# A change to a kernel

A Trainium2 kernel in raw Bass. Each change is traced through the code before it is run; then its result is given, and at the end why.

## The inputs

From the reference program:

~~~python
D_MODEL = 2048
BATCH = 1
SEQ = 512
DEPTH = 2
PLE_DIM = 256
HEAD_DIM = 128
NSA_HEADS = D_MODEL // 256
NSA_KV_GROUPS = 2
NSA_HPG = NSA_HEADS // NSA_KV_GROUPS
NSA_WIDTH = NSA_HEADS * HEAD_DIM
KV_W = NSA_KV_GROUPS * HEAD_DIM
CMP_LEN = 32
CMP_STRIDE = 16
SEL_BLOCK = 64
SEL_TOPK = 16
WINDOW = 512
Q_BLOCK = 128
HG_HEADS = D_MODEL // 256
HG_DK = 128
HG_DV = 128
HG_WIDTH = HG_HEADS * HG_DV
HG_CHUNK = 64
CONV_CH = D_MODEL
CONV_K = 31
N_EVEN = (DEPTH + 1) // 2
N_ODD = DEPTH // 2
DEEPNORM_ALPHA = (2.0 * DEPTH) ** 0.25
DEEPNORM_BETA = (8.0 * DEPTH) ** -0.25
LN_EPS = 1e-5
EVEN_SPLITS = (NSA_WIDTH, KV_W, KV_W, KV_W, KV_W, KV_W, KV_W, NSA_HEADS * 3, NSA_WIDTH,
               HG_HEADS * HG_DK, HG_HEADS * HG_DK, HG_WIDTH, HG_WIDTH)
EVEN_IN = sum(EVEN_SPLITS)
kernel_name = "hybrid_nsa_hgrn2_conformer_deepnorm"
_drawn_inputs = setup_inputs
def setup_inputs(seed: int = 0) -> dict:
    key = jax.random.key(seed)
    ks = jax.random.split(key, 24)
    def nrm(k, shape, scale):
        return jax.random.normal(k, shape, jnp.float32) * scale
    cw = CMP_LEN * HEAD_DIM
    return {
        'x': nrm(ks[0], (BATCH, SEQ, D_MODEL), 1.0),
        'p': nrm(ks[1], (DEPTH, BATCH, SEQ, PLE_DIM), 1.0),
        'ev_w_in': nrm(ks[2], (N_EVEN, D_MODEL, EVEN_IN), D_MODEL ** -0.5),
        'ev_cmp_pe_k': nrm(ks[3], (N_EVEN, CMP_LEN, HEAD_DIM), 0.1),
        'ev_cmp_w1_k': nrm(ks[4], (N_EVEN, cw, HEAD_DIM), cw ** -0.5),
        'ev_cmp_w2_k': nrm(ks[5], (N_EVEN, HEAD_DIM, HEAD_DIM), HEAD_DIM ** -0.5),
        'ev_cmp_pe_v': nrm(ks[6], (N_EVEN, CMP_LEN, HEAD_DIM), 0.1),
        'ev_cmp_w1_v': nrm(ks[7], (N_EVEN, cw, HEAD_DIM), cw ** -0.5),
        'ev_cmp_w2_v': nrm(ks[8], (N_EVEN, HEAD_DIM, HEAD_DIM), HEAD_DIM ** -0.5),
        'ev_hg_norm': 1.0 + nrm(ks[9], (N_EVEN, HG_WIDTH), 0.1),
        'hgrn_lb': nrm(ks[10], (N_EVEN, HG_HEADS * HG_DK), 1.0),
        'ev_w_out': nrm(ks[11], (N_EVEN, NSA_WIDTH + HG_WIDTH, D_MODEL),
                        (NSA_WIDTH + HG_WIDTH) ** -0.5 * DEEPNORM_BETA),
        'od_w_in': nrm(ks[12], (N_ODD, D_MODEL, 3 * CONV_CH), D_MODEL ** -0.5),
        'od_conv_w': nrm(ks[13], (N_ODD, CONV_K, CONV_CH), CONV_K ** -0.5),
        'od_conv_b': nrm(ks[14], (N_ODD, CONV_CH), 0.02),
        'od_ln_g': 1.0 + nrm(ks[15], (N_ODD, CONV_CH), 0.1),
        'od_ln_b': nrm(ks[16], (N_ODD, CONV_CH), 0.02),
        'od_w_out': nrm(ks[17], (N_ODD, CONV_CH, D_MODEL), CONV_CH ** -0.5 * DEEPNORM_BETA),
        'post_ln_g': 1.0 + nrm(ks[18], (DEPTH, D_MODEL), 0.1),
        'post_ln_b': nrm(ks[19], (DEPTH, D_MODEL), 0.02),
        'ple_w': nrm(ks[20], (DEPTH, PLE_DIM, D_MODEL), PLE_DIM ** -0.5),
        'ple_gate_w': nrm(ks[21], (DEPTH, D_MODEL, D_MODEL), D_MODEL ** -0.5),
    }
def setup_inputs(seed=0):
    import zlib
    import numpy as np
    out = dict(_drawn_inputs(seed))
    spreads = {}
    factors = {'ev_cmp_pe_k': 8.0,
     'ev_cmp_w1_k': 8.0,
     'ev_cmp_w2_k': 8.0,
     'ev_cmp_pe_v': 8.0,
     'ev_hg_norm': 4.736,
     'od_conv_b': 8.0,
     'od_ln_g': 3.973,
     'od_ln_b': 24.696}
    for name, (base, spread) in spreads.items():
        noise = np.random.default_rng([zlib.crc32(name.encode()), seed]).standard_normal(out[name].shape)
        drawn = base * np.exp(spread * noise) if base else spread * noise
        out[name] = __import__('jax').numpy.asarray(drawn.astype(out[name].dtype))
    for name, factor in factors.items():
        out[name] = (out[name] * factor).astype(out[name].dtype)
    return out
~~~

## The kernel

This version passes the check below. Parts that the changes do not touch are left out, as marked.

~~~python
import numpy as np
from contextlib import ExitStack
import concourse.bass as bass
from concourse import mybir
P = 128
T = 512
D = 2048
KC = D // P
NT = T // P
HEADS = 8
GROUPS = 2
HPG = HEADS // GROUPS
CMP_LEN, CMP_STRIDE = 32, 16
NCMP = T // CMP_STRIDE - 1
# ... lines 15 to 31 left out
W_TILES = 177
G_PLE = ((61, 85), (157, 181))
# ... lines 34 to 45 stand in the diff
C_CB = C_CG + KC
C_CBIAS = C_CB + KC
# ... lines 48 to 58 left out
def constants():
    t = np.arange(P)[:, None]
    slope = np.broadcast_to(2.0 ** (-8.0 * np.arange(1, HEADS + 1) / HEADS), (P, HEADS))
    seen = (t >= CMP_LEN - 1).astype(np.float32)
    x = np.arange(T)[None, :] - (T - P) - t
    dist = np.where(x <= 0, x, NEG)
    end = np.arange(NCMP) * CMP_STRIDE + CMP_LEN - 1
    tt = np.arange(NT)[None, :, None] * P + t[:, :, None]
    distc = np.where(end <= tt, end - tt, NEG).reshape(P, -1)
# ... lines 68 to 78 stand in the diff
    var_sum=1, ln_step=6, var=1, ln_log=1, ln_guess=1, diag_d=1, diag_r=1, mean_spread=1, dev_spread=1, less_mean=16, normed=16)
class Idx:
# ... lines 81 to 84 left out
    def half(self, off=0):
# ... lines 86 to 94 left out
def build(nc, xT, wall, w1, w2, pT, par_in, masks_in, out):
    F = mybir.dt.float32
    R = mybir.dt.float32r
# ... lines 98 to 101 left out
    x2_dram = nc.dram_tensor("x2_residual", [P, KC * T], F).ap()
    with ExitStack() as ctx:
        def sb(name, shape, dt=F):
            return ctx.enter_context(nc.sbuf_tensor(name, shape, dt))
        sems = {}
        def S(name):
            if name not in sems:
                sems[name] = ctx.enter_context(nc.semaphore(name))
            return sems[name]
        w_raw = sb("w_raw", [P, 2, D])
        w_hi = sb("w_hi", [P, 2, D], R)
        w_lo = sb("w_lo", [P, 2, D], R)
        a_hi = sb("a_hi", [P, KC, T], R)
        a_lo = sb("a_lo", [P, KC, T], R)
        Y = sb("Y", [P, KC * T])
        Z = sb("Z", [P, KC * T])
        tmp = sb("tmp", [P, 2688])
# ... lines 119 to 140 stand in the diff
            return par[:, ds(j + c, 1)] if not isinstance(j, int) else par[:, c + j:c + j + 1]
        def chunk(buf, j):
            return buf[:, ds(j * T, T)] if not isinstance(j, int) else buf[:, j * T:(j + 1) * T]
# ... lines 144 to 155 stand in the diff
        kpT = Z[:, ZU + 1792 + T:ZU + 1792 + 2 * T]
        gg = Z[:, ZU + 3072:ZU + 3584]
        vi = gg
        kk = Z[:, ZU + 3584:ZU + 4096]
        blk = [Z[:, ZU + n * CMP_LEN * HALF:ZU + (n + 1) * CMP_LEN * HALF].rearrange("p (l n) -> p l n", l=CMP_LEN) for n in range(2)]
        sg = tmp[:, 0:T]
        osb = tmp[:, T:2 * T]
# ... lines 163 to 171 stand in the diff
        p_raw0 = vT2 = tmp[:, 0:2 * T]
        gT = tmp[0:GATE_ROWS, 2 * T:3 * T]
        gel_k = tmp[:, 3 * T:3 * T + GROUPS * NCMP]
        gel_v = tmp[:, 3 * T + 64:3 * T + 64 + GROUPS * P]
        w2_sb = tmp[:, 3 * T + 320:3 * T + 320 + 2 * P]
        hidden = [tmp[:, 4 * T + 64 + n * P:4 * T + 64 + (n + 1) * P] for n in range(2)]
# ... lines 178 to 183 left out
        U = [tmp[:, n * UW:(n + 1) * UW] for n in range(2)]
# ... lines 185 to 187 left out
        c_sqs = Z[:, 14 * T:15 * T]
        p_raw1 = Z[:, 14 * T:16 * T]
        POFF = (0, 128, 384, 768)
        TOFF = (0, 512, 1024, 896)
        def prob_of(ti):
            return prob[:, POFF[ti]:POFF[ti] + (ti + 1) * P]
# ... lines 194 to 207 stand in the diff
            ins.then_inc(S(f"bank_free{g.slot}"), 1)
        def landed(w):
            return S(f"w_landed{w.slot}"), w.half(1) * 16
# ... lines 211 to 222 left out
        def _(sp):
            for q in range(4):
                at = slice(q * 4 * T, (q + 1) * 4 * T)
                sp.dma_start(w_raw[:, 0, quarter(q)], wall[0][:, quarter(q)]).then_inc(S(quarter_landed(0, q)), 16)
                sp.dma_start(Z[:, at], xT[:, at]).then_inc(S(f"x_landed{q}"), 16)
# ... lines 228 to 236 left out
        def _(pool):
# ... lines 238 to 245 left out
            def residual(layer):
                for n in range(4):
                    pool.wait_ge(S(f"act_split{layer}"), 4 * (n + 1))
                    src = (xT, x2_dram)[layer][:, n * 4 * T:(n + 1) * 4 * T]
# ... lines 250 to 255 left out
            def store(layer):
                dst = (x2_dram, out)[layer]
# ... lines 258 to 315 left out
        def _(pe):
            def mm(o, l, r, start=True, stop=True):
                return pe.matmul(o, l, r, start=start, stop=stop)
            def gemm(w, g):
# ... lines 320 to 322 left out
                for k in range(KC):
                    hi, lo = w_hi[:, w.slot, k * P:(k + 1) * P], w_lo[:, w.slot, k * P:(k + 1) * P]
# ... lines 325 to 328 left out
            def gate_gemm(w, g):
                pe.wait_ge(S("w_split"), w.n(1))
                pe.wait_ge(S(f"bank_free{g.slot}"), g.half())
                for half in range(2):
                    ts = slice(half * T // 2, (half + 1) * T // 2)
                    for k in range(KC):
                        both = w_hi[:, w.slot, k * P:(k + 1) * P]
# ... lines 336 to 338 left out
            def gemm_pair(w, g, acts, between=None, quarters=False):
                for k in range(KC + LAG):
                    for n, kn in ((0, k), (1, k - LAG)):
# ... lines 342 to 352 left out
                        hi, lo = w_hi[:, wn.slot, at], w_lo[:, wn.slot, at]
# ... lines 354 to 364 left out
            def ple_pack(layer, u, cs=range(8)):
                w = Idx(W_PLE[layer][u])
                for c in cs:
# ... lines 368 to 373 left out
                    for k in range(PLE_K):
                        at = (c * PLE_K + k) * P
                        hi, lo = w_hi[:, w.slot, at:at + P], w_lo[:, w.slot, at:at + P]
# ... lines 377 to 385 left out
            for n in range(2):
# ... lines 387 to 389 left out
                for l in range(CMP_LEN):
                    rows = slice(l % 2 * HALF, (l % 2 + 1) * HALF)
# ... lines 392 to 419 left out
            def scores(g, keys, cmp_too, sem):
                for ti, bank, at in SCORES:
                    n = (ti + 1) * P
                    queries = qT[:, ti * P:(ti + 1) * P]
# ... lines 424 to 427 left out
                    if cmp_too:
                        bank, at = CMP_SCORES[ti]
                        last = mm(bank[:, at:at + NCMP], queries, kcT[g])
                last.then_inc(S(sem), 1)
            def turn_probs(cmp_too, sem):
                if cmp_too:
                    pe.transpose(TB[2][:, 256:384], probc, ident)
                for ti in range(NT):
                    for mj in range(ti + 1):
                        at = TOFF[mj] + (ti - mj) * P
                        last = pe.transpose(TB[at // T][:, at % T:at % T + P], prob_of(ti)[:, mj * P:(mj + 1) * P], ident)
                last.then_inc(S(sem), 1)
            def values(v, g, start, stop):
                for mj in range(NT):
                    n = T - mj * P
# ... lines 443 to 463 stand in the diff
                pe.wait_ge(S("vi_ready"), h)
                for c in range(NT - 1):
                    at = slice(c * P, (c + 1) * P)
# ... lines 467 to 473 stand in the diff
                    last = mm(TB[0][:, at], vi[:, at], AT[:, at], True, c == 0)
                    if c:
                        last = mm(TB[0][:, at], state[:, (c - 1) * P:c * P], qg[:, at], False, True)
                last.then_inc(S("o_done"), 1)
            def square_sums(h):
                pe.wait_ge(S("sq_split"), h)
                mm(X[1][:, :], ones_r[:, :], sq_hi[:, :], True, False)
                mm(X[1][:, :], ones_r[:, :], sq_lo[:, :], False, True).then_inc(S("ms_done"), 1)
            def head(h, g, first=False):
# ... lines 483 to 521 left out
                values(vw, g, False, True).then_inc(S("attn_done"), 1)
                if not first:
# ... lines 524 to 531 stand in the diff
                    at = slice(c * P, (c + 1) * P)
                    last = pe.transpose(TB[0][:, at], viT[:, at], ident)
                last.then_inc(S("vi_turned"), 1)
                pe.wait_ge(S("kpT_ready"), h + 1)
                for c in range(NT - 1):
                    at = slice(c * P, (c + 1) * P)
# ... lines 538 to 546 stand in the diff
                head(h, 0)
            with pe.Fori(HPG, HEADS) as h:
# ... lines 549 to 553 left out
            def last_square():
# ... lines 555 to 559 left out
            def shift(sem, n):
                pe.wait_ge(sem, n)
                mm(X[0][:, :], ones[:, :], ln_sum).then_inc(S("shift_done"), 1)
            def token_mean(n):
                pe.wait_ge(*after("shift_ready", n, 1))
                pe.wait_ge(*after("c_summed", n, KC))
                to_tokens(X[0], ln_sum).then_inc(S("mean_sum"), 1)
            def token_var(n, sqs):
                pe.wait_ge(*after("sq_summed", n, KC))
                to_tokens(TB[2], sqs).then_inc(S("var_sum"), 1)
            def spread_mean(n, diag):
                pe.wait_ge(*after("diag_d", n, 1))
                mm(X[1][:, :], ones[:, :], diag).then_inc(S("mean_spread"), 1)
            def spread_dev(n):
                pe.wait_ge(*after("diag_r", n, 1))
                mm(X[2][:, :], ones[:, :], diag_r).then_inc(S("dev_spread"), 1)
            def second_part(layer, between=None):
                w, g = W_OUT[layer], G_OUT[layer]
                gemm_pair(w, g, f"act_split{layer}", between)
                gemms(w + 2, g + 2, 6)
                gemm(Idx(w + 8), Idx(g + 8))
                shift(*after("half_summed", 2 * layer, KC // 2))
                gemms(w + 9, g + 9, 6)
                gemm(Idx(w + 15), Idx(g + 15))
                n = 2 * layer
                ple_pack(layer, 1, range(0, 2))
                token_mean(n)
                token_var(n, ln_sqs)
                ple_pack(layer, 1, range(2, 4))
                spread_mean(n, diag_d)
                ple_pack(layer, 1, range(4, 5))
                spread_dev(n)
                ple_pack(layer, 1, range(5, 8))
# ... lines 593 to 599 stand in the diff
            gemms(W_CONV + 20, G_CONV + 20, 22)
            token_mean(1)
# ... lines 602 to 610 left out
        def _(act):
# ... lines 612 to 622 left out
            for q in range(4):
                split_quarter(0, q)
                act.wait_ge(S(f"x_landed{q}"), 16)
                for k in range(4 * q, 4 * q + 4):
                    f(a_hi[:, k, :], chunk(Z, k), ACT.Copy).then_inc(S("x_hi"), 1)
                split_quarter(1, q)
            for i in range(1, 13):
# ... lines 630 to 650 left out
                if i == 7:
                    act.wait_ge(S("hidden_summed"), 1)
                    f(gel_k, TB[0][:, 0:GROUPS * NCMP], ACT.Gelu_apprx_tanh).then_inc(S("gelu_done"), 1)
                    act.wait_ge(S("pads_set"), 2)
                    src = TB[1][:, 0:GROUPS * NCMP].rearrange("p (g n) -> p g n", g=GROUPS)
                    for g in range(GROUPS):
                        dst = gel_v[:, g * P:(g + 1) * P].rearrange("p (t n) -> p t n", t=NT)[:, :, 0:NCMP]
                        f(dst, src[:, g:g + 1, :].broadcast_to([P, NT, NCMP]), ACT.Gelu_apprx_tanh).then_inc(S("gelu_done"), 1)
            def prev_hz(h, hz):
                act.wait_ge(S("gemm_done"), hz.n(1))
                f(sg, G[hz.slot][:, :], ACT.Sigmoid).then_inc(S("sg_hz"), 1)
                act.wait_ge(S("vi_turned"), h)
                act.wait_ge(S("decay_q"), h)
                f(vi, TB[0][:, :], ACT.Copy).then_inc(S("vi_ready"), 1)
            def prev_square(h):
                act.wait_ge(S("o_done"), h)
                f(sq_h, TB[0][:, :], ACT.Square).then_inc(S("sq_ready"), 1)
                f(osb, TB[0][:, :], ACT.Copy).then_inc(S("o_copied"), 1)
                act.wait_ge(S("sq_ready"), h)
                f(sq_hi[:, :], sq_h, ACT.Copy).then_inc(S("sq_hi"), 1)
            def prev_rms(h):
# ... lines 672 to 674 left out
                f(rst_h, rst_h, ACT.Exp, scale=-0.5).then_inc(S("rms_inv"), 1)
            def head(h, first=False):
                w = [head_tile(h, k) for k in range(7)]
                def exps(tiles, o):
                    for ti in tiles:
# ... lines 680 to 688 stand in the diff
                    frees(f(gT, G[0][0:GATE_ROWS, :], ACT.Copy), Idx(12))
                else:
# ... lines 691 to 693 left out
                if not first:
                    act.wait_ge(S("level_done"), h * LEVELS)
                frees(f(qT, G[w[0].slot][:, :], ACT.Copy, scale=P ** -0.5), w[0])
                if first:
                    act.wait_ge(S("gates_turned"), 1)
                    f(gates[:, :, :], TB[2][:, 256:256 + 24 * NT].rearrange("p (t b) -> p b t", t=NT), ACT.Sigmoid).then_inc(
# ... lines 700 to 706 left out
                f(sg, G[w[1].slot][:, :], ACT.Sigmoid).then_inc(S("sg_nz"), 1)
# ... lines 708 to 711 left out
                for ti in range(NT):
                    f(probc31[:, ti, :], probc31[:, ti, :], ACT.Exp, bias=nmx[:, 4 + ti:5 + ti],
                      accum_out=rsum[:, 4 + ti:5 + ti]).then_inc(S("exps"), 1)
# ... lines 715 to 717 left out
                f(kk, G[w[2].slot][:, :], ACT.Sigmoid, scale=-1.0).then_inc(S("sg_not"), 1)
                frees(f(sg, G[w[2].slot][:, :], ACT.Sigmoid), w[2])
                act.wait_ge(S("turned_s"), h + 1)
                f(probT[:, 0:T], TB[0][:, :], ACT.Copy).then_inc(S("probT_a"), 1)
# ... lines 722 to 724 left out
                f(gg, sg, ACT.Ln).then_inc(S("logf"), 1)
                split(w[5])
                act.wait_ge(S("turned_w"), h + 1)
                f(probT[:, 0:T], TB[0][:, :], ACT.Copy).then_inc(S("probT_a"), 1)
# ... lines 729 to 736 stand in the diff
                act.wait_ge(S("gemm_done"), w[4].n(1))
                act.wait_ge(S("attn_done"), h + 1)
                frees(f(viT, G[w[4].slot][:, :], ACT.Copy), w[4])
                if not first:
                    act.wait_ge(S("y_hgrn"), h)
# ... lines 742 to 748 stand in the diff
                head(h)
            def ple_out(layer, u, c):
# ... lines 751 to 765 left out
            def square(n, c, dst, used):
                act.wait_ge(*after("centred", n, c + 1))
                if used is not None:
                    act.wait_ge(*after("sq_summed", n, used))
                f(dst, chunk(Y, c), ACT.Square).then_inc(S("squared"), 1)
# ... lines 771 to 776 left out
            def second_part(layer):
# ... lines 778 to 805 left out
                for j in range(KC):
                    act.wait_ge(*after("normed", n_ln, j + 1))
                    f(chunk(Y, j), chunk(Y, j), ACT.Identity, scale=pcol(C_LNG + KC * layer, j),
                      bias=pcol(C_LNB + KC * layer, j)).then_inc(S("x1_ready"), 1)
# ... lines 810 to 904 left out
        def _(dve):
# ... lines 906 to 916 left out
            def wait_alone(*waits):
                for sem, value in waits:
                    dve.wait_ge(S(sem), value)
                if not isinstance(value, int):
                    dve.sem_inc(S("passed"), 1)
# ... lines 922 to 926 left out
            dve.tensor_copy(ones_r[:, :], ones[:, :]).then_inc(S("ones_set"), 1)
# ... lines 928 to 942 left out
            for i in range(1, 13):
# ... lines 944 to 948 left out
                if i == 2:
                    p_low(p_raw0, 1)
                    raw = par[:, C_LBRAW:C_LBRAW + HEADS]
                    tt(lb[:, 0, :], raw, raw, ALU.subtract).then_inc(S("lb_step"), 1)
                if t.base < 4:
# ... lines 954 to 957 left out
                    if g == 0:
                        dve.memset(blk[n][:, :, GROUPS * NCMP:HALF], 0.0).then_inc(S("cmp_pads"), 1)
                    src = G[t.slot][:, :].rearrange("p (n l) -> p l n", l=CMP_STRIDE)
# ... lines 961 to 966 left out
                if i == 5:
                    dve.wait_ge(S("msk_landed"), 16)
                    dve.tensor_copy(msk[:, :], p_raw0[:, 0:MASKS]).then_inc(S("masks_ready"), 1)
# ... lines 970 to 974 left out
                    tt(lb[:, 2, :], lb[:, 1, :], lb[:, 1, :], ALU.subtract).then_inc(S("lb_step"), 1)
                    dve.wait_ge(S("lb_step"), 4)
# ... lines 977 to 982 stand in the diff
                if 10 <= i:
                    value_tile(i - 10)
            def prev_hz(h, hz):
                dve.wait_ge(S("kp_turned"), h)
                dve.tensor_copy(kp[:, 0:3 * P], TB[1][:, 0:3 * P]).then_inc(S("kp_ready"), 1)
                dve.wait_ge(S("sg_hz"), h)
                frees(tt(hz_s, G[hz.slot][:, :], sg, ALU.mult), hz)
            def prev_state(h):
                dve.wait_ge(S("sums_done"), h)
                dve.tensor_copy(state[:, 0:P], TB[2][:, 0:P]).then_inc(S("state_step"), 1)
                dve.wait_ge(S("state_step"), h * 2 - 1)
                stt(state[:, P:2 * P], state[:, 0:P], eglast[:, 1:2], TB[2][:, P:2 * P], op0=ALU.mult, op1=ALU.add).then_inc(
# ... lines 995 to 998 left out
            def split_square(h):
                dve.wait_ge(S("sq_hi"), h)
                tt(sq_lo[:, :], sq_h, sq_hi[:, :].bitcast(F), ALU.subtract).then_inc(S("sq_split"), 1)
            def prev_ms(h):
                dve.wait_ge(S("ms_done"), h)
                ts(rst_h, X[1][:, :], 1.0 / P, EPS, ALU.mult, ALU.add).then_inc(S("ms_ready"), 1)
# ... lines 1005 to 1009 left out
            def head(h, first=False):
                w = [head_tile(h, k) for k in range(7)]
                def logits(tiles, branch):
                    for ti, bank, at in SCORES:
                        n = (ti + 1) * P
                        m = 4 * branch + ti
                        dve.tensor_tensor_reduce(out=prob_of(ti), in0=bias[:, T - n:T], in1=bank[:, at:at + n], scale=1.0,
                                                 scalar=-3e38, op0=ALU.add, op1=ALU.max, accum_out=mx[:, m:m + 1]).then_inc(
                                                     S("logits"), 1)
                def normalise(branch_cols, n_exps, n_norms):
                    lo, hi = branch_cols[0][0], branch_cols[-1][0] + 4
                    dve.wait_ge(S("exps"), h * 12 + n_exps)
                    dve.reciprocal(rg[:, lo:hi], rsum[:, lo:hi]).then_inc(S("norms"), 1)
                    dve.wait_ge(S("norms"), h * 5 + n_norms)
                    for c, b in branch_cols:
                        gcol = gates[:, ds(h * 3 + b, 1), :].rearrange("p a t -> p (a t)") if not first else gates[:, b, :]
                        tt(rg[:, c:c + 4], rg[:, c:c + 4], gcol, ALU.mult).then_inc(S("norms"), 1)
                    dve.wait_ge(S("norms"), h * 5 + n_norms + len(branch_cols))
# ... lines 1028 to 1076 stand in the diff
                else:
                    prev_hz(h, before(w[5]))
# ... lines 1079 to 1087 left out
                ts(bias[:, 0:T], par[:, C_DIST:C_DIST + T], slope, None, ALU.mult).then_inc(S("bias_ready"), 1)
                ts(bias[:, T:], par[:, C_DISTC:C_DISTC + NT * NCMP], slope, None, ALU.mult).then_inc(S("bias_ready"), 1)
# ... lines 1090 to 1094 left out
                for ti, (bank, at) in enumerate(CMP_SCORES):
                    dve.tensor_tensor_reduce(out=probc31[:, ti, :], in0=bias[:, T + ti * NCMP:T + (ti + 1) * NCMP],
                                             in1=bank[:, at:at + NCMP], scale=1.0, scalar=-3e38,
                                             op0=ALU.add, op1=ALU.max, accum_out=mx[:, 4 + ti:5 + ti]).then_inc(S("logits"), 1)
                dve.wait_ge(S("logits"), h * 12 + 8)
                ts(nmx[:, 0:8], mx[:, 0:8], -1.0, None, ALU.mult).then_inc(S("neg_max"), 1)
                normalise(((0, 1), (4, 0)), 8, 1)
                for ti in range(NT):
                    ts(prob_of(ti), prob_of(ti), rg[:, ti:ti + 1], None, ALU.mult).then_inc(S("probs"), 1)
# ... lines 1104 to 1108 left out
                ts(nmx[:, 8:12], mx[:, 8:12], -1.0, None, ALU.mult).then_inc(S("neg_max"), 1)
# ... lines 1110 to 1112 left out
                ts(sg, sg, omlb, lbh, ALU.mult, ALU.add).then_inc(S("f_step"), 1)
                dve.wait_ge(S("f_step"), h + 1)
                ts(sg, sg, LN_FLOOR, None, ALU.max).then_inc(S("f_ready"), 1)
                ts(kk, kk, omlb, None, ALU.mult).then_inc(S("k_ready"), 1)
                dve.tensor_copy(probT[:, T:2 * T], TB[1][:, :]).then_inc(S("probT_v"), 1)
                dve.tensor_copy(probT[:, 2 * T:2 * T + 256], TB[2][:, 0:256]).then_inc(S("probT_v"), 1)
                tt(probcT.rearrange("p (c t) -> p c t", c=NT), TB[2][:, 256:384].unsqueeze(1).broadcast_to([P, NT, P]),
                   par[:, C_TILE:C_TILE + NT].unsqueeze(2).broadcast_to([P, NT, P]), ALU.mult).then_inc(S("probT_v"), 1)
# ... lines 1121 to 1123 left out
                for ti in range(NT):
                    ts(prob_of(ti), prob_of(ti), rg[:, 8 + ti:9 + ti], None, ALU.mult).then_inc(S("probs"), 1)
                dve.wait_ge(S("logf"), h + 1)
                for c in range(NT):
                    at = gg[:, c * P:(c + 1) * P]
# ... lines 1129 to 1131 left out
                dve.tensor_copy(probT[:, T:2 * T], TB[1][:, :]).then_inc(S("probT_v"), 1)
                dve.tensor_copy(probT[:, 2 * T:2 * T + 256], TB[2][:, 0:256]).then_inc(S("probT_v"), 1)
# ... lines 1134 to 1149 stand in the diff
                dve.wait_ge(S("attn_done"), h + 1)
                tt(chunk(Y, h), O[:, :], nz_s, ALU.mult).then_inc(S("y_attn"), 1)
# ... lines 1152 to 1175 stand in the diff
            prev_hz(HEADS, Idx(W_PLE[0][0] - 1))
            split(Idx(W_OUT[0]))
# ... lines 1178 to 1186 left out
            def centre(n, c):
                tt(chunk(Y, c), chunk(Y, c), c_shift if n == 1 else ln_shift, ALU.subtract).then_inc(S("centred"), 1)
# ... lines 1189 to 1228 left out
            def second_part(layer):
# ... lines 1230 to 1323 left out
            EVEN, ODD = TB[0][:, :], TB[1][:, :]
            def conv(j, k, i, u):
# ... lines 1326 to 1330 left out
                for n in range(CONV_K):
                    src, acc = U[u][:, n:n + T], (EVEN, ODD)[n % 2]
# ... lines 1333 to 1387 left out
def kernel(x, p, ev_w_in, ev_cmp_pe_k, ev_cmp_w1_k, ev_cmp_w2_k, ev_cmp_pe_v, ev_cmp_w1_v, ev_cmp_w2_v, ev_hg_norm,
# ... lines 1389 to 1393 left out
    at, parts = 0, {}
# ... lines 1395 to 1411 left out
    second = [np.concatenate([ple(n)[:1], out_w[n], ple(n)[1:], tiles(gate[n])]) for n in range(2)]
# ... lines 1413 to 1415 left out
    cols, masks = constants()
# ... lines 1417 to 1421 left out
    arrays = {
        "xT": chunks(np.asarray(x)[0].T),
        "wall": wall,
        "w1": np.stack([w1(ev_cmp_w1_k), w1(ev_cmp_w1_v)]),
        "w2": np.concatenate([np.asarray(ev_cmp_w2_k)[0], np.asarray(ev_cmp_w2_v)[0]], axis=1),
        "pT": np.stack([chunks(np.asarray(p)[n, 0].T) for n in range(2)]),
        "par": par,
# ... lines 1429 to 1435 stand in the diff
    r = run_bass_kernel_spmd(nc, [arrays], core_ids=[0])
    y = r.results[0]["out"]
    return np.ascontiguousarray(y.reshape(P, KC, T).transpose(2, 1, 0)).reshape(1, T, D)
~~~

## The check

Each version is built for the chip and then run in the instruction-level simulator with its race detector on. The run must end, and the outputs must be finite and agree with the reference within bounds. A version can fail by a data race, a semaphore race, a deadlock, NaN or inf, wrong values, a read of memory that it has not written, or a refusal by the build. The simulator fills memory that was never written with NaN and refuses most reads of bytes that still belong to an earlier tile. The race detector takes semaphore waits and drains, with what follows from them, as order. Queue order serves between TensorE's matmuls and transposes, except in the row-tile case below; on another engine it does not order a compute instruction's write after an earlier compute instruction's read, whatever the distance. It also counts as data races, when nothing orders them, two engines on one PSUM bank and 32-partition quadrant, reads included; two matmuls from different row tiles of one tiling mode into one bank and quadrant; and two Pool instructions in which different Q7 cores both read or both write the same 16 partitions, the cores being counted from each operand's start partition. A wait on an engine's compute instruction covers its earlier compute instructions. Most reads of SBUF or PSUM bytes last written under another tensor's name are refused, padding included.

## Change 1, to the kernel above

~~~diff
--- before.py
+++ after.py
@@ -34,12 +34,16 @@
 G_OUT = (69, 165)
 G_GATE = (93, 189)
 G_CONV = 109
-LEVEL_ROWS = (64, 96, 128, 128, 128, 128)
-HALVES = (64, 32, 16, 8, 4, 2, 1)
-LEVELS = 7
-COPIES = 8
+HALVES = (64, 32, 16, 8)
+LEVELS = 1 + len(HALVES)
+BLOCK = 32
+BLOCKS = 16
+NEAR = 8
+BANDS = tuple(range(NEAR))
+BAND_AT = tuple(sum(BLOCK // NEAR * (NEAR - m) for m in range(n)) for n in range(NEAR + 1))
+NEAR_COLS = BAND_AT[NEAR]
 HALF = P // 2
-MASKS = P + len(HALVES) * HALF
+MASKS = NEAR_COLS + BLOCK // 2
 C_LNG = 0
 C_LNB = C_LNG + 32
 C_CG = C_LNB + 32
@@ -68,11 +72,11 @@
     tile = np.arange(P)[:, None] // 32 == np.arange(NT)[None, :]
     cols = np.concatenate([slope, seen, np.eye(P), dist, distc, tile], axis=1).astype(np.float32)
     masks = np.zeros((P, MASKS), np.float32)
-    masks[:, :P] = np.eye(P)
-    s, u = np.arange(P)[:, None], np.arange(P)
-    for e, half in enumerate(HALVES):
-        second = u[u % (2 * half) >= half]
-        masks[:, P + e * HALF:P + (e + 1) * HALF] = (s // (2 * half) == second // (2 * half)) & (s % (2 * half) < half)
+    s, u = np.arange(P)[:, None] % BLOCK, np.arange(BLOCK)
+    for n in BANDS:
+        masks[:, BAND_AT[n]:BAND_AT[n + 1]] = s == u[u % NEAR >= n] - n
+    second = u[u % (2 * NEAR) >= NEAR]
+    masks[:, NEAR_COLS:] = (s // (2 * NEAR) == second // (2 * NEAR)) & (s % (2 * NEAR) < NEAR)
     return cols, masks
 LN_COUNTS = dict(
     half_summed=4, shift_done=1, shift_ready=1, sums_set=3, centred=16, c_summed=16, squared=16, sq_summed=16, mean_sum=1,
@@ -119,22 +123,20 @@
         par = sb("par", [P, NPAR])
         msk = sb("msk", [P, MASKS], U8)
         ones = sb("ones", [P, P])
+        ones_r = sb("ones_r", [P, P], R)
         p_hi = sb("p_hi", [P, PLE_K, T], R)
         p_lo = sb("p_lo", [P, PLE_K, T], R)
         bias = sb("bias", [P, T + NT * NCMP])
         kcs = sb("kcs", [P, GROUPS, NCMP + T])
-        ring_last = sb("ring_last", [P, T])
-        ones_r = sb("ones_r", [P, P], R)
+        qb = sb("qb", [P, BLOCKS, NEAR_COLS])
         sq_hi = sb("sq_hi", [P, T], R)
         sq_lo = sb("sq_lo", [P, T], R)
         vc4 = sb("vc4", [P, GROUPS, P])
         gates = sb("gates", [P, 3 * HEADS, NT])
-        mx = sb("mx", [P, 12])
-        nmx = sb("nmx", [P, 12])
-        rsum = sb("rsum", [P, 12])
-        rg = sb("rg", [P, 12])
+        mx = nmx = sb("nmx", [P, 12])
+        rsum = rg = sb("rg", [P, 12])
         eglast = sb("eglast", [P, NT])
-        stat = sb("stat", [P, 5 * NT])
+        stat = bias[:, 0:5 * NT]
         lb = sb("lb", [P, 4, HEADS])
         ident = par[:, C_ID:C_ID + P]
         def pcol(c, j):
@@ -144,12 +146,11 @@
         kwT, vs, vw = [[Z[:, (2 * n + g) * T:(2 * n + g + 1) * T] for g in range(GROUPS)] for n in range(1, 4)]
         kcT = [kcs[:, g, 0:NCMP] for g in range(GROUPS)]
         ksT = [kcs[:, g, NCMP:NCMP + T] for g in range(GROUPS)]
-        qp = Z[:, 0:NT * (P + HALF)].rearrange("p (c n) -> p c n", c=NT)
-        qq, pair = qp[:, :, 0:P], qp[:, :, P:P + HALF]
+        qq = qb[:, :, 0:BLOCK]
         ZU = 8 * T
         prob = Z[:, ZU:ZU + 1280]
         qT = Z[:, ZU + 1280:ZU + 1792]
-        ring = [Z[:, ZU + T * r:ZU + T * (r + 1)] for r in range(3)] + [ring_last[:, :]]
+        ring = [Z[:, ZU + T * r:ZU + T * (r + 1)] for r in range(3)] + [Z[:, T:2 * T]]
         kp = Z[:, ZU:ZU + T]
         probT = Z[:, ZU + 1792:ZU + 3072]
         viT = Z[:, ZU + 1792:ZU + 1792 + T]
@@ -163,9 +164,10 @@
         qg = tmp[:, 2 * T:3 * T]
         sq_h = rst_h = qg
         state = tmp[:, 3 * T:3 * T + 3 * P]
-        probcT = tmp[:, 4 * T:5 * T]
+        probcT = Z[:, 0:T]
         AT = tmp[:, 4 * T:5 * T]
         probc = tmp[:, 5 * T:5 * T + P]
+        near_sum = tmp[:, 3 * T + 3 * P:4 * T].rearrange("p (c n) -> p c n", c=NT)
         probc31 = probc.rearrange("p (t n) -> p t n", t=NT)[:, :, 0:NCMP]
         nz_s = Y[:, 7 * T:8 * T]
         hz_s = Y[:, 15 * T:16 * T]
@@ -194,14 +196,25 @@
         def pb(name):
             return ctx.enter_context(nc.psum_tensor(name, [P, T], F))
         G = [pb("G0"), pb("G1")]
-        X = [pb("X0"), pb("X1"), pb("X2")]
+        X12 = ctx.enter_context(nc.psum_tensor("X12", [P, 2 * T], F))
+        X = [pb("X0"), X12[:, 0:T], X12[:, T:2 * T]]
         TB = [pb("T0"), pb("T1"), pb("T2")]
         O = X[0]
-        NEAR_BANKS = (X[1], TB[2])
-        LEVEL_AT = (None, (X[2], 0), (X[2], 256), (X[0], 0), (X[0], 256), (X[1], 0), (X[1], 256))
-        LEVEL_BANK_DONE = (1, 3, 3, 5, 5, 7, 7)
+        near = X12[:, :].rearrange("p (c n) -> p c n", c=NT)[:, :, 0:NEAR_COLS]
+        LEVEL_OUT = (TB[2][:, 0:4 * HALF], X[0][:, 0:4 * BLOCK], X[0][:, 4 * BLOCK:4 * BLOCK + HALF],
+                     X[0][:, 4 * BLOCK + HALF:4 * BLOCK + 2 * HALF])
         SCORES = ((3, X[0], 0), (2, X[1], NCMP), (0, X[2], 288 + NCMP), (1, X[2], NCMP))
         CMP_SCORES = ((X[2], 288), (X[2], 0), (X[1], 0), (X[2], 448))
+        def tiled(buf, n):
+            return buf.rearrange("p (c b n) -> p c b n", c=NT, n=n)
+        def second_halves(buf, half):
+            if half == HALF:
+                return buf.rearrange("p (c b) n -> p c b n", c=NT)[:, :, 2:4, :]
+            if half == BLOCK:
+                return buf.rearrange("p (a s) n -> p a s n", s=2)[:, :, 1, :]
+            return buf.rearrange("p a (s n) -> p a s n", n=2 * half)[:, :, :, half:2 * half]
+        def blocked(buf):
+            return buf.rearrange("p (a n) -> p a n", n=BLOCK)
         def drained(g):
             return S(f"bank_free{g.slot}"), g.half(1)
         def frees(ins, g):
@@ -443,21 +456,25 @@
                     last = mm(O[:, mj * P:T], v[g][:, mj * P:(mj + 1) * P], probT[:, TOFF[mj]:TOFF[mj] + n],
                               start and mj == 0, stop and mj == NT - 1)
                 return last
-            def level(h, l):
-                pe.wait_ge(S("level_ready"), h * LEVELS + l + 1)
+            def near_products(h):
+                pe.wait_ge(S("level_ready"), h * LEVELS + 1)
                 for c in range(NT):
-                    cs = slice(c * P, (c + 1) * P)
-                    if l == 0:
-                        at = c % 2 * (P + HALF)
-                        last = mm(NEAR_BANKS[c // 2][:, at:at + P + HALF], kk[:, cs], qp[:, c, :])
-                        continue
-                    bank, at = LEVEL_AT[l]
-                    e = l - 1
-                    half = HALVES[e]
-                    keys = ring[e % 4][:, cs]
-                    queries = keys.rearrange("p (b n) -> p b n", n=2 * half)[:, :, half:2 * half]
-                    rows = LEVEL_ROWS[e]
-                    last = mm(bank[0:rows, at + c * HALF:at + (c + 1) * HALF], keys[:, 0:rows], queries)
+                    for b in range(P // BLOCK):
+                        rows = slice(b * BLOCK, (b + 1) * BLOCK)
+                        keys = kk[:, c * P + b * BLOCK:c * P + (b + 1) * BLOCK]
+                        last = mm(near[rows, c, :], keys, qb[:, c * (P // BLOCK) + b, :])
+                last.then_inc(S("level_done"), 1)
+            def level(h, e):
+                pe.wait_ge(S("level_ready"), h * LEVELS + e + 2)
+                half = HALVES[e]
+                width = max(2 * half, BLOCK)
+                used = width - half
+                out = LEVEL_OUT[e].rearrange("p (c n) -> p c n", c=NT)
+                for c in range(NT):
+                    keys = ring[e][:, c * P:(c + 1) * P]
+                    for lo in range(0, P, width):
+                        queries = keys[:, lo:lo + width].rearrange("p (b n) -> p b n", n=2 * half)[:, :, half:2 * half]
+                        last = mm(out[lo:lo + used, c, :], keys[:, lo:lo + used], queries)
                 last.then_inc(S("level_done"), 1)
             def state_sums(h):
                 pe.wait_ge(S("kp_ready"), h)
@@ -467,7 +484,7 @@
                     last = mm(TB[2][:, at], kp[:, at], vi[:, at])
                 last.then_inc(S("sums_done"), 1)
             def hgrn_out(h):
-                pe.wait_ge(S("level_copied"), h * COPIES)
+                pe.wait_ge(S("level_copied"), h * 4)
                 pe.wait_ge(S("state_ready"), h)
                 for c in range(NT):
                     at = slice(c * P, (c + 1) * P)
@@ -524,8 +541,8 @@
                     pe.wait_ge(S("ms_ready"), h)
                 pe.wait_ge(S("k_ready"), h + 1)
                 pe.wait_ge(*drained(w[3]))
-                for l in range(3):
-                    level(h, l)
+                near_products(h)
+                level(h, 0)
                 gemm(w[5], w[5])
                 pe.wait_ge(*drained(w[4]))
                 for c in range(NT):
@@ -538,9 +555,8 @@
                     last = pe.transpose(TB[1][:, at], kpT[:, at], ident)
                 last.then_inc(S("kp_turned"), 1)
                 pe.wait_ge(S("y_attn"), h + 1)
-                pe.wait_ge(S("level_copied"), h * COPIES + 2)
-                for l in range(3, LEVELS):
-                    level(h, l)
+                for e in range(1, len(HALVES)):
+                    level(h, e)
             pe.wait_ge(S("par_landed"), 16)
             head(0, 0, first=True)
             with pe.Fori(1, HPG) as h:
@@ -593,7 +609,7 @@
                 w, g = W_GATE[layer], G_GATE[layer]
                 gemm_pair(w, g, f"x1_split{layer}")
                 gemms(w + 2, g + 2, KC - 2)
-            second_part(0, {2: last_square})
+            second_part(0, {4: last_square})
             gemm_pair(W_CONV, G_CONV, "x2_split")
             gemms(W_CONV + 2, G_CONV + 2, 18)
             shift(S("first_summed"), C_FIRST + 1)
@@ -680,9 +696,12 @@
                         f(prob_of(ti), prob_of(ti), ACT.Exp, bias=nmx[:, o + ti:o + ti + 1],
                           accum_out=rsum[:, o + ti:o + ti + 1]).then_inc(S("exps"), 1)
                 def decay(e):
-                    act.wait_ge(S("gap"), h * 13 + 2 * e + 3)
-                    buf = ring[e % 4] if e >= 0 else pair
-                    f(buf, buf, ACT.Exp).then_inc(S("decay"), 1)
+                    act.wait_ge(S("gap"), h * 15 + 2 * e + 9)
+                    f(ring[e], ring[e], ACT.Exp).then_inc(S("decay"), 1)
+                def decay_bands(lo, hi):
+                    act.wait_ge(S("gap"), h * 15 + hi - 1)
+                    cols = qb[:, :, BAND_AT[lo]:BAND_AT[hi]]
+                    f(cols, cols, ACT.Exp).then_inc(S("decay"), 1)
                 split(w[1])
                 if first:
                     act.wait_ge(S("gemm_done"), W_HEAD)
@@ -729,8 +748,9 @@
                 act.wait_ge(S("gemm_done"), w[3].n(1))
                 act.wait_ge(S("logf"), h + 1)
                 f(sg, G[w[3].slot][:, :], ACT.Sigmoid).then_inc(S("sg_hq"), 1)
-                for e in range(-1, 3):
-                    decay(e)
+                decay_bands(1, 3)
+                decay_bands(3, NEAR)
+                decay(0)
                 if not first:
                     prev_rms(h)
                 split(w[6])
@@ -742,7 +762,7 @@
                 f(qg, gg, ACT.Exp).then_inc(S("decay_q"), 1)
                 act.wait_ge(S("gap_k"), h + 1)
                 f(kpT[:, 0:3 * P], kpT[:, 0:3 * P], ACT.Exp).then_inc(S("decay_k"), 1)
-                for e in range(3, 6):
+                for e in range(1, len(HALVES)):
                     decay(e)
             head(0, first=True)
             with act.Fori(1, HEADS) as h:
@@ -977,6 +997,7 @@
                     ts(lb[:, 3, :], lb[:, 2, :], -1.0, 1.0, ALU.mult, ALU.add).then_inc(S("lb_step"), 1)
                 if i == 8:
                     dve.wait_ge(S("cmp_done"), 1)
+                    dve.memset(AT, 0.0).then_inc(S("AT_zeroed"), 1)
                     dve.tensor_copy(kcs[:, :, 0:NCMP], X[2][:, 0:GROUPS * NCMP].rearrange("p (g n) -> p g n", g=GROUPS)).then_inc(
                         S("cmp_ready"), 1)
                     dve.tensor_copy(vc4[:, :, :].rearrange("p g d -> p (g d)"), TB[2][:, 0:GROUPS * P]).then_inc(S("cmp_ready"), 1)
@@ -1028,49 +1049,64 @@
                 def halves(e, buf):
                     v = buf.rearrange("p (b n) -> p b n", n=2 * HALVES[e])
                     return v[:, :, 0:HALVES[e]], v[:, :, HALVES[e]:2 * HALVES[e]]
-                def tiled(buf, n):
-                    return buf.rearrange("p (c b n) -> p c b n" if len(buf.shape) == 2 else "p c (b n) -> p c b n",
-                                         **(dict(c=NT, n=n) if len(buf.shape) == 2 else dict(n=n)))
-                def gap_pair():
-                    g = tiled(gg, 2)
-                    tt(pair, g[:, :, :, 1], g[:, :, :, 0], ALU.subtract).then_inc(S("gap"), 1)
-                def gate_pair():
-                    dve.wait_ge(S("decay"), h * LEVELS + 1)
-                    tt(pair, pair, tiled(qq, 2)[:, :, :, 1], ALU.mult).then_inc(S("level_ready"), 1)
+                def band(n):
+                    return qb[:, :, BAND_AT[n]:BAND_AT[n + 1]].rearrange("p a (s n) -> p a s n", s=BLOCK // NEAR)
+                def gap_bands():
+                    g = blocked(gg).rearrange("p a (s n) -> p a s n", n=NEAR)
+                    for n in BANDS[1:]:
+                        tt(band(n), g[:, :, :, n:NEAR], g[:, :, :, 0:NEAR - n], ALU.subtract).then_inc(S("gap"), 1)
+                def gate_bands():
+                    for n in BANDS[1:]:
+                        if n in (1, 3):
+                            dve.wait_ge(S("decay"), h * 6 + (1 if n == 1 else 2))
+                        last = tt(band(n), band(n), band(0)[:, :, :, n:NEAR], ALU.mult)
+                    last.then_inc(S("level_ready"), 1)
                 def gap(e):
                     g1, g2 = halves(e, gg)
-                    r1, r2 = halves(e, ring[e % 4])
+                    r1, r2 = halves(e, ring[e])
                     ref = g1[:, :, HALVES[e] - 1:HALVES[e]].broadcast_to(list(g1.shape))
                     tt(r1, ref, g1, ALU.subtract).then_inc(S("gap"), 1)
                     tt(r2, g2, ref, ALU.subtract).then_inc(S("gap"), 1)
                 def gate_level(e):
-                    dve.wait_ge(S("decay"), h * LEVELS + (e + 2))
-                    r1, _ = halves(e, ring[e % 4])
+                    dve.wait_ge(S("decay"), h * 6 + (e + 3))
+                    r1, _ = halves(e, ring[e])
                     k1, _ = halves(e, kk)
-                    r2, q2 = [tiled(b, 2 * HALVES[e])[:, :, :, HALVES[e]:2 * HALVES[e]] for b in (ring[e % 4], qq)]
+                    r2, q2 = second_halves(blocked(ring[e]), HALVES[e]), second_halves(qq, HALVES[e])
                     tt(r1, r1, k1, ALU.mult).then_inc(S("level_k"), 1)
                     tt(r2, r2, q2, ALU.mult).then_inc(S("level_ready"), 1)
+                def mask(lo, hi, n):
+                    m = msk[:, lo:hi].rearrange("p (a s n) -> p a s n", a=1, n=n)
+                    return m.broadcast_to([P, NT] + list(m.shape)[2:])
                 def take_near():
                     dve.wait_ge(S("level_done"), h * LEVELS + 1)
-                    mask = [msk[:, at:at + n].unsqueeze(1).broadcast_to([P, 2, n]) for at, n in ((0, P), (P + 6 * HALF, HALF))]
-                    both = [b[:, 0:2 * (P + HALF)].rearrange("p (c n) -> p c n", c=2) for b in NEAR_BANKS]
-                    for n, src in enumerate(both):
-                        last = tt(AT[:, n * 2 * P:(n + 1) * 2 * P].rearrange("p (c n) -> p c n", c=2), src[:, :, 0:P], mask[0], ALU.mult)
+                    sums = near_sum.rearrange("p c (s n) -> p c s n", n=NEAR)
+                    for n in BANDS:
+                        src = near[:, :, BAND_AT[n]:BAND_AT[n + 1]].rearrange("p c (s n) -> p c s n", n=NEAR - n)
+                        m = mask(BAND_AT[n], BAND_AT[n + 1], NEAR - n)
+                        if n == 0:
+                            last = tt(sums, src, m, ALU.mult)
+                        else:
+                            wait_alone(("near_copied", h * 9 + n))
+                            last = dve.copy_predicated(sums[:, :, :, n:NEAR], m, src)
+                        last.then_inc(S("near_copied"), 1)
+                def take_blocks(e):
+                    dve.wait_ge(S("level_done"), h * LEVELS + min(e, 1) * (LEVELS - 2) + 2)
+                    half = HALVES[e]
+                    src = LEVEL_OUT[e].rearrange("p (c n) -> p c n", c=NT)
+                    for lo in range(0, P, 2 * half):
+                        rows = slice(lo, lo + half)
+                        last = dve.tensor_copy(AT.rearrange("p (c n) -> p c n", c=NT)[rows, :, lo + half:lo + 2 * half], src[rows, :, :])
                     last.then_inc(S("level_copied"), 1)
-                    wait_alone(("level_copied", h * COPIES + 1))
-                    for n, src in enumerate(both):
-                        last = dve.copy_predicated(tiled(AT, 2)[:, 2 * n:2 * n + 2, :, 1], mask[1], src[:, :, P:P + HALF])
+                def take_last():
+                    wait_alone(("near_copied", h * 9 + NEAR))
+                    dst = near_sum.rearrange("p c (s n) -> p c s n", n=2 * NEAR)[:, :, :, NEAR:2 * NEAR]
+                    src = LEVEL_OUT[3].rearrange("p (c s n) -> p c s n", c=NT, n=NEAR)
+                    dve.copy_predicated(dst, mask(NEAR_COLS, MASKS, NEAR), src).then_inc(S("near_copied"), 1)
+                    wait_alone(("near_copied", h * 9 + NEAR + 1))
+                    for lo in range(0, P, BLOCK):
+                        rows = slice(lo, lo + BLOCK)
+                        last = dve.tensor_copy(AT.rearrange("p (c n) -> p c n", c=NT)[rows, :, lo:lo + BLOCK], near_sum[rows, :, :])
                     last.then_inc(S("level_copied"), 1)
-                def take_level(l):
-                    wait_alone(("level_copied", h * COPIES + l + 1), ("level_done", h * LEVELS + LEVEL_BANK_DONE[l]))
-                    rows = LEVEL_ROWS[l - 1]
-                    bank, at = LEVEL_AT[l]
-                    half = HALVES[l - 1]
-                    src = bank[:, at:at + NT * HALF].rearrange("p (c b n) -> p c b n", c=NT, n=half)
-                    m0 = P + (l - 1) * HALF
-                    m = msk[:, m0:m0 + HALF].rearrange("p (a b n) -> p a b n", a=1, n=half).broadcast_to([P, NT, HALF // half, half])
-                    dst = tiled(AT, 2 * half)[:, :, :, half:2 * half]
-                    dve.copy_predicated(dst[0:rows], m[0:rows], src[0:rows]).then_inc(S("level_copied"), 1)
                 split(w[1])
                 if first:
                     value_tile(3)
@@ -1134,16 +1170,14 @@
                 if not first:
                     prev_ms(h)
                 dve.wait_ge(S("scan"), h * 4 + 4)
-                gap_pair()
-                for e in range(3):
-                    gap(e)
+                gap_bands()
+                gap(0)
                 dve.wait_ge(S("sg_hq"), h + 1)
-                frees(tt(qq, *[b.rearrange("p (c n) -> p c n", c=NT) for b in (G[w[3].slot][:, :], sg)], ALU.mult), w[3])
+                frees(tt(qq, blocked(G[w[3].slot][:, :]), blocked(sg), ALU.mult), w[3])
                 dve.wait_ge(S("k_ready"), h + 1)
                 dve.wait_ge(*drained(w[3]))
-                gate_pair()
-                for e in range(3):
-                    gate_level(e)
+                gate_bands()
+                gate_level(0)
                 if not first:
                     prev_y(h)
                 split(w[6])
@@ -1152,24 +1186,22 @@
                 g3 = gg[:, 0:3 * P].rearrange("p (c t) -> p c t", c=NT - 1)
                 tt(kpT[:, 0:3 * P].rearrange("p (c t) -> p c t", c=NT - 1), g3[:, :, P - 1:P].broadcast_to([P, NT - 1, P]), g3,
                    ALU.subtract).then_inc(S("gap_k"), 1)
-                gap(3)
-                dve.wait_ge(S("level_done"), h * LEVELS + 3)
-                for e in range(4, 6):
+                for e in range(1, len(HALVES)):
                     gap(e)
                 dve.wait_ge(S("decay_q"), h + 1)
                 dve.tensor_copy(eglast[:, :], qg.rearrange("p (c t) -> p c t", c=NT)[:, :, P - 1]).then_inc(S("eglast"), 1)
                 dve.wait_ge(S("eglast"), h + 1)
-                q3 = qg.rearrange("p (c t) -> p c t", c=NT)
-                tt(q3, q3, qq, ALU.mult).then_inc(S("q_decayed"), 1)
+                tt(blocked(qg), blocked(qg), qq, ALU.mult).then_inc(S("q_decayed"), 1)
                 dve.wait_ge(S("decay_k"), h + 1)
                 tt(kpT[:, 0:3 * P], kpT[:, 0:3 * P], kk[:, 0:3 * P], ALU.mult).then_inc(S("kpT_ready"), 1)
+                for e in range(1, len(HALVES)):
+                    gate_level(e)
                 take_near()
-                for l in range(1, 3):
-                    take_level(l)
-                for e in range(3, 6):
-                    gate_level(e)
-                for l in range(3, LEVELS):
-                    take_level(l)
+                take_blocks(0)
+                take_blocks(1)
+                take_last()
+                wait_alone(("level_copied", h * 4 + 3))
+                take_blocks(2)
             head(0, first=True)
             with dve.Fori(1, HEADS) as h:
                 head(h)
@@ -1429,7 +1461,7 @@
         "masks": masks,
     }
     arrays = {n + "_in": np.ascontiguousarray(v) for n, v in arrays.items()}
-    nc = bacc.Bacc("TRN2", target_bir_lowering=False, num_devices=1, dynamic_dma_scratch_size=4096)
+    nc = bacc.Bacc("TRN2", target_bir_lowering=False, num_devices=1, dynamic_dma_scratch_size=1024)
     args = [nc.dram_tensor(n, v.shape, mybir.dt.from_np(v.dtype), kind="ExternalInput").ap() for n, v in arrays.items()]
     out = nc.dram_tensor("out", (P, KC * T), mybir.dt.float32, kind="ExternalOutput").ap()
     build(nc, *args, out)
~~~

### Trace

1. The diff in order.
 - Constants: `HALVES` has four entries, `LEVELS` = 5, `NEAR_COLS` = 4·(8+…+1) = 144, `MASKS` = 160.
 - Masks: eight band masks, then 16 columns for half 8.
 - SBUF: `ring_last` goes, `qb` [P,16,144] arrives, `mx`/`nmx` and `rsum`/`rg` merge, `stat` lies on `bias`, `ring[3]` is `Z[:, T:2T]`, `probcT` is `Z[:, 0:T]`, `near_sum` is `tmp[3T+384:4T]`.
 - PSUM: X1 and X2 become `X12`; `near` and `LEVEL_OUT` are placed.
 - PE: `near_products`, a new `level`, the `hgrn_out` wait at `h * 4`, `last_square` moved from key 2 to 4.
 - ACT: `decay` and `decay_bands` with new counts.
 - DVE: AT memset, band gaps and gates, `take_near`, `take_blocks`, `take_last`, new order.
 - Scratch 4096 to 1024.

2. Space. The large tensors: w 3·16384 = 49152, a/Y/Z 4·32768 = 131072, tmp 10752, making 190976. Then msk 160, ones and ones_r 1024, p_hi/p_lo 8192 (PLE_K = 2), bias 2544, kcs 4344, qb 9216, sq 4096, vc4 1024, gates 384, nmx and rg 96, eglast 16, lb 128: 222200 without `par`. The limit is about 229376 − 1024, leaving about 6,000 bytes, or about 1,500 columns, for `par`. Parts: 64 for LN, 3·16 for CG/CB/CBIAS, 777 from `cols`, probably 496 conv taps, 16 for the norm and lb columns and 64 for `ev_cmp_pe_k` and `ev_cmp_pe_v`: about 1465 columns. `NPAR` is left out, so the total is not certain, but it appears to fit. Whether 1024 bytes of scratch serve the Pool DMAs is not shown.

3. PSUM and matmul shapes. Banks: G0, G1, X12 (two), X0, T0 to T2, eight in all. `near` chunk c starts at column 256c and takes 144, so each matmul stays in one bank. Output rows start at 0, 32, 64 or 96 with 32 stationary columns: legal column tiles, all with the full row group. Several groups in one bank use start, but none accumulates, so cleared bits do no harm (the Trainium skill's PSUM page on two groups in a bank).
 Level e=0: width 128, used 64, out 64×64 in TB2. e=1: width 64, lo 0 and 64, 32×32. e=2: width 32, used 16, 16×16. e=3: width 32, used 24, queries 2×8, out 24×16 at X0 columns 192:256. All shapes match.

4. Does `take_last` read rows 24 to 31 of each quadrant, which e=3 never writes? Yes: `src = LEVEL_OUT[3]` has 128 rows. X0 was filled across 128 rows and 512 columns by `values` on `O`, under the same tensor, and `y_attn` was awaited before the levels. The stale values are finite; the mask demands `s % 16 < 8`, and 24…31 mod 16 is 8…15. `copy_predicated` drops them. Closed.

5. Numbers. Band n holds q·exp(g_u − g_{u−n}) against all 32 keys; the mask keeps `s == u - n`. With n = 0…7 inside 8-blocks, half 8 by `take_last`, then 16, 32 and 64 by `take_blocks`, the causal triangle is complete. `near_sum` starts as src×mask over all [P,4,4,8], so it is wholly written. `take_last` puts 32×32 blocks on AT's diagonal; `take_blocks(2)` then overwrites rows lo:lo+16, columns lo+16:lo+32. The rest of AT stays zero from the memset. Exponents are non-positive differences within one 128 scan.

6. Counts per head. `gap`: 7 + 2 + 6 = 15; bands wait 2 and 7, `decay(0)` 9, `decay(3)` 15. `decay`: 2 + 4 = 6; `gate_bands` waits 1 and 2, `gate_level(e)` waits e+3, up to 6. `level_ready`: 1 + 4; PE waits 1 and e+2. `level_done`: 5; `take_near` waits 1, `take_blocks(0)` 2, `take_blocks(1)` 0+3+2 = 5. `near_copied`: 8 + 1 = 9; waits 1…7, 8, 9. `level_copied`: blocks 0, 1, last give 3, awaited, then 4; `hgrn_out` at `h * 4`. For h = 3 the same offsets sit on 45, 18, 15, 27 and 12. The last head runs to 120, 48, 40, 72 and 32. All agree.

7. Is there a cycle? DVE does bands and gap 0, then `gate_bands` needs `sg_hq` and two decays, which ACT issues before `prev_rms`. PE takes near and level 0, gemm, turns, then `kpT_ready`, which DVE gives before `gate_level(1)`. ACT's decays 1 to 3 follow `decay_k`, whose `gap_k` precedes gaps 1 to 3. DVE waits `level_done` 5 only after all `gate_level`s. No cycle inside the head.

8. AT. `wait_ge(S("cmp_done"), 1)` precedes the memset; `hidden` and the tail of `w2_sb` (up to 4T+64) feed the compression finished by then. `AT_zeroed` is never awaited: does that leave a write after write? DVE later waits on its own `logits`, which covers the earlier memset. In head h+1 AT is rewritten after `split_square` waited `sq_hi`, which follows ACT's wait on `o_done`, PE's last AT read. Closed.

9. qb. Bands are rewritten in head h+1 after DVE waited `level_done` for near(h). Its own reads of `qq`, `q_decayed` included, precede the last `level_ready`, which PE's fifth `level_done` requires and DVE waits in `take_blocks(1)`. `near_sum` is rewritten after the self-wait at `level_copied` 4h+3. Closed.

10. Z moves. `kwT, vs, vw` occupy 2T to 8T, so 0 to 2T is free in the heads. `probcT` is rewritten after DVE waited `attn_done`; `ring[3]` after `level_done`. Rings 0 to 2 lie on prob and qT; prob's readers are done by the turned probabilities, and ACT waits `level_done` at `h * LEVELS` before writing qT.

11. Merged small tensors. `ts(nmx[:, 0:8], mx[:, 0:8]…)` is in place after `logits` 8; new logits come a head later, after DVE waited the `exps` that read nmx. `reciprocal(rg, rsum)` is in place after `exps`; ACT's next accumulator write waits on a later DVE `neg_max`, which covers rg's readers. `stat` on `bias`: bias is read by the logits, which are self-awaited. The stat code is left out.

12. Operand rules. DVE starts are partitions 0, 32, 64, 96; patterns have three free dims; `take_near` takes one PSUM input spanning two banks, which the Trainium skill's advanced-details page allows. X0 is written while DVE reads X12 and TB2: different banks. The next head's scores into X0 and X2 are guarded by left-out waits; DVE's last bank read is now X0, where it was X1, and both must precede the next head's first scores.

13. `{4: last_square}` delays the last square sums by two k steps. It needs activation chunks 3 and 4 to be split without waiting on `ms_done`; the ACT and DVE lines deciding that are left out. This is the least visible place.

14. Weighing: every printed count, shape and ordering closes. The riskiest new access is `take_last`'s read of unwritten rows, closed by the mask and by `O`'s earlier full write. What remains is the unseen SBUF total and the moved `last_square`; neither shows a fault. A pass is forecast.

Verdict before the run: it passes the check (chance of passing: 75 in 100).

### Result

The version passed the check.

## Why change 1 passed

A near version failed with a data race:

~~~text
RaceCondition: Single-core race (core 0)
READ(ones) without proper synchronization with prior op WRITE(ones_r_49) which is DVE instruction #2, but this READ is only synchronized with DVE instructions through #1.
Prior Instruction I-6377 : DVE TensorCopy wait:S[ones_set]>=1 out=[dt.float32r@ones_r_49_set:[[128, 128], [1, 128]]] in=[dt.float32@ones_set:[[128, 128], [1, 128]]]  update:S[ones_set]++1
Current Instruction I-560 :  PE Matmult wait:S[ones_set]>=1 out=[dt.float32@X0_set:[[512, 128], [1, 128]]] in=[dt.float32@ones_set:[[128, 128], [1, 128]], dt.float32@ones_set:[[128, 128], [1, 128]]] start_tensor_calc=True stop_tensor_calc=True tile_size=(128, 128) tile_position=(0, 0) 
~~~

From that version to this one:

~~~diff
--- before.py
+++ after.py
@@ -123,7 +123,6 @@
         par = sb("par", [P, NPAR])
         msk = sb("msk", [P, MASKS], U8)
-        ones_at = nc.sbuf_base
         ones = sb("ones", [P, P])
-        ones_r = nc.alloc_sbuf_tensor_at("ones_r", [P, P], R, offset=ones_at)
+        ones_r = sb("ones_r", [P, P], R)
         p_hi = sb("p_hi", [P, PLE_K, T], R)
         p_lo = sb("p_lo", [P, PLE_K, T], R)
@@ -135,10 +134,8 @@
         vc4 = sb("vc4", [P, GROUPS, P])
         gates = sb("gates", [P, 3 * HEADS, NT])
-        mx = sb("mx", [P, 12])
-        nmx = sb("nmx", [P, 12])
-        rsum = sb("rsum", [P, 12])
-        rg = sb("rg", [P, 12])
+        mx = nmx = sb("nmx", [P, 12])
+        rsum = rg = sb("rg", [P, 12])
         eglast = sb("eglast", [P, NT])
-        stat = sb("stat", [P, 5 * NT])
+        stat = bias[:, 0:5 * NT]
         lb = sb("lb", [P, 4, HEADS])
         ident = par[:, C_ID:C_ID + P]
@@ -1203,6 +1200,7 @@
                 take_blocks(0)
                 take_blocks(1)
+                take_last()
+                wait_alone(("level_copied", h * 4 + 3))
                 take_blocks(2)
-                take_last()
             head(0, first=True)
             with dve.Fori(1, HEADS) as h:
~~~

The memory saving is where this could most easily have broken. This version keeps `ones_r = sb("ones_r", [P, P], R)` as its own tensor.

The near version placed `ones_r` with `nc.alloc_sbuf_tensor_at(..., offset=ones_at)` on the bytes of `ones`. `dve.tensor_copy(ones_r[:, :], ones[:, :])` then rewrote `ones` in place as DVE instruction #2. I-560, a PE matmul into X0 with `ones` as both operands, waits only `S[ones_set]>=1`. That covers DVE instruction #1, so the message names the copy I-6377 as the unordered write. The line that issues I-560 is left out.

With separate bytes the same wait is enough, because the copy no longer writes what I-560 reads. The printed readers of `ones_r`, in `square_sums`, wait `sq_split`. That is a later DVE increment, so it covers the copy. The deciding rule is in the message: a wait orders a reader only behind the producer's instructions it reaches.

Elsewhere `take_last()` copies whole 32x32 blocks of AT, so it must come before `take_blocks(2)`. `wait_alone(("level_copied", h * 4 + 3))` orders the two writes.

On a chip. No chip run of this version is shown, and a pass in the simulator leaves that open.

The trace in hindsight. The forecast was right. Steps 5 and 6 carried the decisive reasoning: coverage of the triangle, with `take_blocks(2)` after `take_last()`, and counts of 15, 6, 5, 9 and 4 per head, which recount. Step 4 closed the unwritten rows. The trace never examined where `ones_r` lies, the one placement shown to fail in the near version. The pass settles, for the simulator, step 2's unseen `NPAR` and 1024-byte scratch, step 11's `stat`, step 12's left-out score guards and step 13's moved `last_square`; all of these rested on left-out lines.

To carry over. When a tensor is moved or overlaid to save SBUF, list every reader of the bytes beneath it and check that a wait or an explicit drain orders each one against the new writer, whichever of the two comes first, even if the writer stores the same values. Where block copies overlap, check which is written last.
